# A change to a kernel

A Trainium2 kernel in raw Bass. Each change is traced through the code before it is run; then its result is given, and at the end why.

## The inputs

From the reference program:

~~~python
D_MODEL = 1024
BATCH = 1
SEQ = 256
DEPTH = 4
DEC_BATCH = 8
DEC_SEQ = 8
PAST_LEN = 2048
PAGE_SIZE = 128
F32 = jnp.float32
N_MIXERS = 3
N_A = (DEPTH + 2) // N_MIXERS
N_B = (DEPTH + 1) // N_MIXERS
N_C = DEPTH // N_MIXERS
EXPAND = 2
BRANCH = EXPAND * D_MODEL
CONV_W = 4
EPS = 1e-6
LRU_WIDTH = BRANCH
LRU_BLOCKS = 8
LRU_BLOCK = LRU_WIDTH // LRU_BLOCKS
LRU_C = 8.0
SSD_HEAD_DIM = 64
SSD_HEADS = BRANCH // SSD_HEAD_DIM
SSD_STATE = 128
SSD_GROUPS = 8
SSD_CONV_DIM = BRANCH + 2 * SSD_GROUPS * SSD_STATE
SSD_CHUNK = 128
HGRN_KEY_DIM = 128
HGRN_HEADS = BRANCH // HGRN_KEY_DIM
HGRN_VAL_DIM = BRANCH // HGRN_HEADS
HGRN_CHUNK = 16
N_MEM = 256
X_HEADS = 4
X_HEAD_DIM = D_MODEL // X_HEADS
kernel_name = 'hybrid_rglru_ssd_hgrn2_memxattn_step'
~~~

The reference program's inputs, by name, type and shape:

~~~text
x_prompt: float32 [1, 256, 1024]
x_sample: float32 [8, 8, 1024]
mem_prompt: float32 [1, 256, 1024]
state_rglru_conv: float32 [2, 8, 3, 2048]
state_rglru_h: float32 [2, 8, 2048]
state_ssd_conv: float32 [1, 8, 3, 4096]
state_ssd: float32 [1, 8, 32, 64, 128]
state_hgrn: float32 [1, 8, 16, 128, 128]
cache_mem_k: float32 [4, 8, 256, 4, 256]
cache_mem_v: float32 [4, 8, 256, 4, 256]
norm_g: float32 [4, 4, 1024]
mem_norm_g: float32 [4, 1024]
rg_w_in: float32 [2, 1024, 4096]
rg_conv_w: float32 [2, 4, 2048]
rg_conv_b: float32 [2, 2048]
rg_w_a: float32 [2, 8, 256, 256]
rg_b_a: float32 [2, 2048]
rg_w_x: float32 [2, 8, 256, 256]
rg_b_x: float32 [2, 2048]
rg_lambda: float32 [2, 2048]
rg_w_out: float32 [2, 2048, 1024]
ssd_w_in: float32 [1, 1024, 6176]
ssd_conv_w: float32 [1, 4, 4096]
ssd_conv_b: float32 [1, 4096]
ssd_dt_bias: float32 [1, 32]
ssd_a_log: float32 [1, 32]
ssd_d: float32 [1, 32]
ssd_norm_g: float32 [1, 2048]
ssd_w_out: float32 [1, 2048, 1024]
hg_w_in: float32 [1, 1024, 8192]
hg_lower_bounds: float32 [4, 2048]
hg_norm_g: float32 [1, 2048]
hg_w_out: float32 [1, 2048, 1024]
x_w_q: float32 [4, 1024, 1024]
x_w_k: float32 [4, 1024, 1024]
x_w_v: float32 [4, 1024, 1024]
x_w_o: float32 [4, 1024, 1024]
~~~

## The kernel

This version passes the check below. Parts that the changes do not touch are left out, as marked.

~~~python
from contextlib import ExitStack
import concourse.bass as bass
from concourse import mybir
F32 = mybir.dt.float32
F32R = mybir.dt.float32r
ALU = mybir.AluOpType
ACT = mybir.ActivationFunctionType
AX = mybir.AxisListType.X
P = 128
D = 1024
KD = D // P
BR = 2 * D
# ... lines 13 to 19 left out
XH = 4
EPS = 1e-6
GROUPS = 8
SEG = NL + 3
EXT = SEQ + 3 + NB * SEG
# ... lines 25 to 30 stand in the diff
SIG_SET = "sigmoid_and_others"
EXP_SET = "natural_log_exp_and_others"
MIX_UNITS, ATT_UNITS, OUT_UNITS = 8 * GROUPS, 32, 16
MIX_AT = [0, 96, 192, 304]
# ... lines 35 to 40 stand in the diff
    def enter(self, i, i0, per):
        self.i, self.i0, self.per, self.n0 = i, i0, per, self.n
    def leave(self, times):
        assert self.n == self.n0 + self.per, ("counted", self.n - self.n0, "stated", self.per)
        self.n, self.i = self.n0 + times * self.per, None
    def at(self, d=0):
        if self.i is None:
            return self.n + d
        return self.i * self.per + (self.n + d - self.i0 * self.per)
# ... lines 50 to 59 left out
def trunk(nc, A, OUT):
    with ExitStack() as ctx:
        def sb(name, shape, dt=F32):
            return ctx.enter_context(nc.sbuf_tensor(name, shape, dt))
# ... lines 64 to 83 left out
        def past(name, n):
            _, scale, base = shared.get(name, (name, 1, 0))
            if scale > 1:
                n = n * scale
            return S(name), (n + base if base else n)
        def S(name):
            name = shared.get(name, (name,))[0]
            if name not in sems:
                sems[name] = ctx.enter_context(nc.semaphore(name))
            return sems[name]
# ... lines 94 to 101 stand in the diff
        s_later = sb("s_later", [P, NS])
        s_block = sb("s_block", [P, NB])
        restart = sb("restart", [P, NT])
        par = sb("par", [P, 6, P])
        smallc = sb("smallc", [P, 512])
        rs = sb("rs", [P, NT])
        wdth, wdtl = sb("wdth", [P, KD, 32], F32R), sb("wdtl", [P, KD, 32], F32R)
        dmask = sb("dmask", [P, 72])
        with ExitStack() as layout:
            def lay(name, shape, dt=F32):
                return layout.enter_context(nc.sbuf_tensor(name, shape, dt))
            Oh16, Ol16 = lay("Oh16", [P, 16, NT], F32R), lay("Ol16", [P, 16, NT], F32R)
            hg_osq, hg_rs = lay("hg_osq", [P, 2, NT])[:], lay("hg_rs", [P, 2, NT])[:]
        Oh, Ol = sb("Oh", [P, KD, NT], F32R), sb("Ol", [P, KD, NT], F32R)
        WORK2 = 2 * KD * NT
        work2 = sb("work2", [P, WORK2])
        ug = sb("ug", [P, 2, 2, CV + 1], F32R)
        WORK = 15984
        work = sb("work", [P, WORK])
        ps = ctx.enter_context(nc.psum_tensor("ps", [P, 8, 512], F32))
        def carver(start, work=work, WORK=WORK):
            at = [start]
            def carve(*shape):
# ... lines 125 to 129 left out
                assert at[0] <= WORK, at[0]
# ... lines 131 to 137 left out
        Y, SQ = carve(KD, NT), carve(KD, NT)
# ... lines 139 to 143 left out
        landed = [S(f"w_landed{s}") for s in range(SLOTS)]
        hi_ready, lo_ready, used = S("w_hi_ready"), S("w_lo_ready"), S("w_used")
        def after(stage, i, i0, what):
            if stage == "hg":
                return MIX_AT[2] + 8 * (i - i0) + {"g": 2, "q": 4, "f": 6, "v": 8}[what]
            base = {("rg", 0): MIX_AT[0], ("rg", 8): MIX_AT[3], ("ssd", 0): MIX_AT[1]}[stage, i0]
            firsts = {"rg": {"u": 2, "g": 4, "r": 6}, "ssd": {"bc": 2, "x": 4, "z": 6}}[stage]
            later_ = {"rg": {"u": 0, "g": 2, "out": 4, "r": 6}, "ssd": {"bc": 0, "x": 2, "z": 4, "out": 6}}[stage]
# ... lines 152 to 169 left out
        def gates_of(wa, wx, g):
            def f(dst, q):
                h, k = q // 2, q % 2
                src = (wa, wx)[h].rearrange("g i (j c) -> (g i) j c", c=P)[bass.ds(g * 256 + k * P, P)]
                return dst[:, 2 * k:2 * k + 2, h * P:(h + 1) * P], src
            return f
        lam_e, lb_e, tmp32 = smallc[:, 352:384], smallc[:, 384:448], smallc[:, 448:512]
        hg_gt = sb("hg_gt", [P, 2, 40])
        hg_B, hg_A, hg_eA = sb("hg_B", [P, 4, 8])[:], sb("hg_A", [P, 4, 9])[:], sb("hg_eA", [P, 4, 9])[:]
        hg_eg, hg_en, hg_cur = sb("hg_eg", [P, 2, 8])[:], sb("hg_en", [P, 2, 8])[:], sb("hg_cur", [P, 3, 2])[:]
# ... lines 180 to 184 left out
        block = ctx.enter_context(nc.Block())
# ... lines 186 to 234 left out
        @block.sync
        def _(sp):
            blocks = Count()
            def put(load):
# ... lines 239 to 245 stand in the diff
                blocks.n += 1
            rows = [("norm_g", "l j (t c) -> (l j t) c", 0, 0), ("rg_conv_w", "l k (t c) -> (l k t) c", 1, 0),
                    ("rg_conv_b", "l (t c) -> (l t) c", 2, 0), ("rg_b_a", "l (t c) -> (l t) c", 2, 32),
                    ("rg_b_x", "l (t c) -> (l t) c", 2, 64), ("rg_lambda", "l (t c) -> (l t) c", 2, 96),
# ... lines 250 to 255 left out
            for name, how, tile, r0 in rows:
                src = A[name].rearrange(how, c=P)
                sp.dma_start(par_rows[r0:r0 + src.shape[0], tile, :], src).then_inc(S("in_par"), 16)
            with nc.allow_non_contiguous_dma(reason="32 values, spread over the partitions"):
                d = A["ssd_d"].rearrange("l (t h) -> l h t", h=2)
                for h in range(2):
                    sp.dma_start(dcol[64 * h:64 * h + 64, :], d[0:1, h, :].broadcast_to([64, 16])).then_inc(S("in_head"), 16)
            sp.dma_start(dtb, A["ssd_dt_bias"][0:1, :].broadcast_to([P, 32])).then_inc(S("in_head"), 16)
# ... lines 264 to 270 stand in the diff
                with sp.Fori(i0 + 2, i0 + GROUPS) as i:
                    blocks.enter(i, i0 + 2, 4)
                    body(i)
                    blocks.leave(GROUPS - 2)
            def rg_store(l, i):
                c0 = (i - 8 * l) * 256
                cols = bass.ds(c0, 256)
                sp.wait_ge(*past("rg_so_ready", i + 1))
                flat = rg_so.rearrange("p t c -> p (t c)")
                for o, n, r in ((OUT["rgc_p"][l, 0, :, cols], 3, 0),
                                (OUT["rgc_s"][l].rearrange("b k c -> (b k) c")[:, cols], 24, 3),
                                (OUT["rgh_p"][l, :, cols], 1, 27), (OUT["rgh_s"][l, :, cols], 8, 28)):
                    sp.dma_start(o, flat[r:r + n, :]).then_inc(S("rg_stored"), 16)
            def rg(l):
                i0 = 8 * l
                wa, wx = A["rg_w_a"][l], A["rg_w_x"][l]
                def hist(i):
                    cols = bass.ds((i - i0) * 256, 256)
                    if i0 or not first(i) or i > 0:
                        sp.wait_ge(*past("rg_ht_full", i))
                    flat = rg_hist.rearrange("p t c -> p (t c)")
                    sp.dma_start(flat[0:24, :], A["state_rglru_conv"][l].rearrange("b k c -> (b k) c")[:, cols]).then_inc(S("rg_hist_in"), 16)
                    sp.dma_start(flat[24:32, :], A["state_rglru_h"][l][:, cols]).then_inc(S("rg_hist_in"), 16)
                def body(i):
                    c0 = (i - i0) * 256
                    put(cols_of(w_rg(l), c0))
                    put(cols_of(w_rg(l), c0 + BR))
                    if not (first(i) and i == i0):
                        hist(i)
                        put(rows_of(A["rg_w_out"][l], c0 - 256))
                    put(gates_of(wa, wx, i - i0))
                    if first(i) and i == i0:
                        sp.wait_ge(*past("h_ready", KD * (1 if l == 0 else 10)))
                        hist(i)
                    elif not first(i):
# ... lines 306 to 313 stand in the diff
                sq = OUT["ss_p"][0, 0].rearrange("(g t h) p n -> g (h p) t n", t=2, h=2)
                def one(v, i):
                    return v[bass.ds(i, 1)]
# ... lines 317 to 321 left out
                def store(i):
                    sp.wait_ge(*past("sd_so_ready", i + 1))
                    sp.wait_ge(*past("sd_sf_read", i + 1))
                    for t in range(2):
                        sp.dma_start(one(so, i)[0, t], sd_s0[:, t]).then_inc(S("sd_stored"), 16)
                    sp.dma_start(one(sq, i)[0], sd_sf).then_inc(S("sd_stored"), 16)
                    flat = sd_so.rearrange("p t c -> p (t c)")
                    for c0, n, at in ((BR + i * P, P, 0), (BR + 1024 + i * P, P, P), (i * 256, 256, 256)):
                        sp.dma_start(OUT["sc_p"][0, 0][:, bass.ds(c0, n)], flat[0:3, at:at + n]).then_inc(S("sd_so_out"), 16)
                        sp.dma_start(OUT["sc_s"][0].rearrange("b k c -> (b k) c")[:, bass.ds(c0, n)], flat[3:27, at:at + n]).then_inc(S("sd_so_out"), 16)
# ... lines 332 to 337 left out
                def body(i):
# ... lines 339 to 342 left out
                    if not first(i):
                        store(i - 2)
# ... lines 345 to 351 left out
                    else:
                        put(rows_of(A["ssd_w_out"][0], i * 256 - 256))
                two_peeled(0, body)
# ... lines 355 to 361 stand in the diff
                sq = OUT["hs_p"][0, 0].rearrange("(g t) k v -> g k t v", t=2)
                def load(i):
                    if not first(i) or i > 0:
# ... lines 365 to 367 left out
                def store(i):
                    sp.wait_ge(*past("hg_sn_read", i * 4 + 4))
                    sp.wait_ge(*past("hg_sf_read", i * 2 + 2))
                    for t in range(2):
                        sp.dma_start(so[bass.ds(i, 1)][0, t], hg_s0[:, t]).then_inc(S("hg_stored"), 16)
                    sp.dma_start(sq[bass.ds(i, 1)][0], hg_sf).then_inc(S("hg_stored"), 16)
                def body(i):
                    put(cols_of(w_hg, i * 256 + 3 * BR))
                    put(cols_of(w_hg, i * 256))
                    if not first(i):
                        store(i - 2)
# ... lines 379 to 386 left out
                for c in range(4):
                    for kc in range(2):
                        put(cols_of(w[kc * D:(kc + 1) * D, :], c * 256))
                    if c == 0:
                        store(6)
# ... lines 392 to 401 stand in the diff
                seen = layer * 2 * NB * 2
                def cache(n):
                    b, half = n % 16 // 2, n % 2
                    src = A["cache_mem_k" if n < 16 else "cache_mem_v"][layer, b, half * P:(half + 1) * P].rearrange("m h d -> m (h d)")
                    if n >= 4 or layer:
                        sp.wait_ge(*past("at_kb_used", seen + n - 3))
                    sp.dma_start(at_kb[n % 4], src).then_inc(S(f"at_kb_in{n % 4}"), 16)
                for h in range(4):
                    put(cols_of(A["x_w_q"][layer], h * 256))
                sp.wait_ge(*past("at_area", layer + 1))
                for n in range(4):
                    cache(n)
                sp.wait_ge(*past("at_v_ready", layer * XH + XH))
                sp.dma_start(OUT["mv"][layer, 0].rearrange("(a p) h d -> p a (h d)", p=P), at_v).then_inc(S("at_v_out"), 16)
                for h in range(4):
# ... lines 417 to 430 stand in the diff
            sp.wait_ge(*past("out_y", 32))
            sp.wait_ge(*past("rg_stored", 2 * GROUPS * 64))
            sp.wait_ge(*past("sd_stored", GROUPS * 48))
# ... lines 434 to 439 left out
        def _(pe):
            units = Count()
            fresh = []
            def halves(n=1):
                pe.wait_ge(hi_ready, units.at(n))
                pe.wait_ge(lo_ready, units.at(n))
# ... lines 446 to 466 stand in the diff
                for q in range(4):
                    t = 4 * half + q
                    wait_read(t)
                    for k in range(2):
                        mm = three(ps[:, bank(t), 0:NT], (half, 4 * k + q), Oh[:, k, :], Ol[:, k, :], k == 0, k == 1)
# ... lines 472 to 474 left out
            def sum_squares(n, bank, width=NT):
                for k in range(KD):
                    pe.wait_ge(*past("sq_ready", n * KD + k + 1))
                    mm = pe.matmul(ps[:, bank, 0:width], ones[:], SQ[:, k, 0:width], start=(k == 0), stop=(k == KD - 1))
# ... lines 479 to 484 left out
            for n, tiles in enumerate(items):
# ... lines 486 to 493 left out
                for j, tile in enumerate(tiles):
# ... lines 495 to 500 left out
            def rg(l):
# ... lines 502 to 534 left out
                def take_ri(i):
                    pe.wait_ge(*past("rg_u_ready", i + 1))
                    if not (first(i) and i == i0):
                        pe.wait_ge(*past("y_added", y_count(i - 1, 8)))
                    for m in range(2):
                        pe.wait_ge(hi_ready, units.at(1))
# ... lines 541 to 551 stand in the diff
                take_gate(i0)
                take_ri(i0)
                with pe.Fori(i0 + 1, i0 + GROUPS) as i:
                    units.enter(i, i0 + 1, 8)
# ... lines 556 to 559 left out
                    units.leave(GROUPS - 1)
                take_out(i0 + 7, 1)
            def ssd():
                pe.wait_ge(*past("h_ready", 4 * KD))
                pe.wait_ge(*past("sd_wdt", 1))
                for T in range(3):
                    t0 = (0, P, NT - P)[T]
                    for k in range(KD):
                        for n, (x, w) in enumerate(((Hh, wdth), (Hh, wdtl), (Hl, wdth))):
                            mm = pe.matmul(ps[:, 0, 32 * T:32 * T + 32], x[:, k, t0:t0 + P], w[:, k, :],
# ... lines 570 to 590 left out
                def take_x(i, half):
                    if half == 0 and not (first(i) and i == 0):
                        pe.wait_ge(*past("sd_in_ready", i))
                    project(2 + half, half)
# ... lines 595 to 615 left out
                def dta(T, h, n, rows=slice(0, P)):
                    return sd_tc[rows, 1, T, h:h + 1].broadcast_to([rows.stop - rows.start, n])
                sm = slice(64, P)
                def mix2(i):
                    for T, bank, read in ((0, 4, "sd_xt_read"), (1, 5, "sd_xs_read")):
                        pe.wait_ge(*past(read, i + 1))
                        for h in range(4):
                            mm = pe.matmul(ps[:, bank, h * P:(h + 1) * P], dta(T, h, P), upper[:], start=True, stop=True)
# ... lines 624 to 637 left out
                def mix3(i):
                    pe.wait_ge(*past("sd_s0_in", i * 32 + 32))
                    for n, read in enumerate(("sd_seg0_ready", "sd_seg1_ready", "sd_seg2_ready", "sd_eo_read")):
# ... lines 641 to 652 left out
                    for t in range(2):
# ... lines 654 to 658 left out
                        bank = 5 + t
                        pe.matmul(ps[:, bank, 320:448], sd_s1[:, t, :], sd_f[:, 1, P:2 * P], start=True, stop=True)
                        for j in range(2):
                            h = 2 * t + j
                            rows = slice(64 * j, 64 * j + 64)
                            for T in range(2):
                                pe.matmul(ps[rows, bank, T * P:(T + 1) * P], sd_xt[:, T, h, :], sd_e[:, T, h, :], start=True, stop=True)
                            pe.matmul(ps[rows, bank, 256:320], sd_xt[sm, 2, h, :], sd_e[sm, 2, h, 0:64], start=True, stop=True)
                        for b in range(NB):
                            c = SEQ + NL * b
                            mm = pe.matmul(ps[:, bank, 448 + NL * b:456 + NL * b], sd_st[:, t, b, :], sd_f[:, 1, c:c + NL], start=True, stop=True)
                        mm.then_inc(S(f"sd_y{t}_full"), 1)
                    for n, (bank, read) in enumerate(((7, None), (4, "sd_sf_read"), (5, "sd_y0_read"), (6, "sd_y1_read"))):
                        t, half = n // 2, n % 2
# ... lines 673 to 675 left out
                        pe.matmul(ps[:, bank, :], xw, sd_bm[sm, 4 * half:4 * half + 4, :].rearrange("p b n -> p (b n)"), start=True, stop=True).then_inc(S(f"sd_sn{n}_full"), 1)
# ... lines 677 to 701 left out
                with pe.Fori(1, GROUPS) as i:
                    units.enter(i, 1, 8)
# ... lines 704 to 712 left out
                    units.leave(GROUPS - 1)
# ... lines 714 to 718 left out
            def hg():
# ... lines 720 to 744 left out
                def gain(i, h, half):
                    if h == 0 and half == 0:
# ... lines 747 to 749 left out
                    else:
                        pe.wait_ge(*past("hg_sn_read", i * 4 + (2 * h + half)))
                    v = hg_vm[64:P, 4 * half:4 * half + 4, h * P:(h + 1) * P]
# ... lines 753 to 777 left out
                def body(i, mixed):
# ... lines 779 to 791 left out
                    pe.wait_ge(*past("hg_g_read", i + 1))
                    project(0, 0)
                    project(1, 1)
                    if mixed:
# ... lines 796 to 807 stand in the diff
                    turn_and_score(i, 1)
                    states(i, 1)
                    outputs(i, 1)
                body(0, False)
                with pe.Fori(1, GROUPS) as i:
                    units.enter(i, 1, 8)
                    body(i, True)
                    units.leave(GROUPS - 1)
# ... lines 816 to 830 left out
            def attention(L):
# ... lines 832 to 837 left out
                def turn_memory(h):
# ... lines 839 to 843 left out
                    for c in range(2):
                        t = 2 * (h % XH) + c
                        for a in range(2):
                            src = (at_kt if h < XH else at_vt)[:, t, a * P:(a + 1) * P]
                            mm = pe.transpose(ps[:, 4 + h % 2, 256 * a + P * c:256 * a + P * (c + 1)], src, ident[:])
# ... lines 849 to 875 left out
                def cache_scores(n):
# ... lines 877 to 880 left out
                    rows = slice(32 * (b % 4), 32 * (b % 4) + 32)
                    for c in range(KD):
                        mm = pe.matmul(ps[rows, 7, at:at + P], at_qz[:, b, c, :], at_kbt[:, n % 2, c, :], start=(c == 0), stop=(c == KD - 1))
# ... lines 884 to 923 left out
                for n in range(16):
                    b, a = n // 2, n % 2
                    pe.wait_ge(*past(f"at_kb_in{n % 4}", 16 * (8 * L + 4 + n // 4 + 1)))
                    rows, at = slice(32 * (b % 4), 32 * (b % 4) + 32), 256 * (b // 4)
                    for h in range(XH):
                        mm = pe.matmul(ps[rows, 7, at:at + 256], at_ptz[:, a, b, h, :], at_kb[n % 4][:, h * 256:(h + 1) * 256],
# ... lines 930 to 944 left out
            rg(0)
            attention(0)
            ssd()
            attention(1)
            hg()
            attention(2)
            rg(1)
            attention(3)
            for k in range(KD):
                pe.wait_ge(*past("x_ready", 2 * DEPTH * KD + k + 1))
                for a in range(3):
                    t0 = (0, P, NT - P)[a]
                    mm = pe.transpose(ps[:, k, a * P:(a + 1) * P], X[:, k, t0:t0 + P], ident[:])
                mm.then_inc(S("yt_full"), 1)
        @block.gpsimd
        def _(pool):
            steps = Chain(pool, S("pool_steps"))
            def mask(out, pattern, base, mult, op, src=None):
                steps.did(pool.affine_select(out=out, in_=out if src is None else src, pattern=pattern, compare_op=op,
                                             fill=0.0, base=base, channel_multiplier=mult))
# ... lines 965 to 971 stand in the diff
            steps.sync()
            mask(ident[:], [[-1, P]], 0, 1, ALU.is_equal)
            mask(upper[:], [[1, P]], 0, -1, ALU.is_ge)
# ... lines 975 to 985 left out
            v = restart[:, 0:SEQ].rearrange("p (c t) -> p c t", t=16)
            steps.did(pool.memset(v[:, :, 0:1], 0.0))
            v = restart[:, SEQ:NT].rearrange("p (c t) -> p c t", t=8)
# ... lines 989 to 1005 stand in the diff
            nx = Count()
            def split():
                n = nx.n
                slot, half = n // 2 % SLOTS, n % 2
                if nx.i is None:
# ... lines 1011 to 1022 stand in the diff
                    src(k)
                    act.activation(SQ[:, k, 0:sq_width[0]], sq_src[0][:, k], ACT.Square).then_inc(S("sq_ready"), 1)
            sq_width, sq_src = [NT], [None]
            def square(src, wait, width=NT):
                sq_width[0], sq_src[0] = width, src
                squares(0, wait)
            def root(n, bank, width=NT):
                act.wait_ge(*past("ssq_full", n + 1))
                act.wait_ge(*past("rs_used", n)) if n else None
                steps.did(act.activation(rs[:, 0:width], ps[:, bank, 0:width], ACT.Ln, bias=eps_c, scale=1.0 / D))
                steps.sync()
                act.activation(rs[:, 0:width], rs[:, 0:width], ACT.Exp, scale=-0.5).then_inc(S("rs_ready"), 1)
            def high(n):
                for k in range(KD):
                    act.wait_ge(*past("h_full", KD * n + k + 1))
                    w = NMEM if n % 3 == 1 else NT
                    src = memh if n % 3 == 1 else Y
                    act.activation(Hh[:, k, 0:w], src[:, k, 0:w], ACT.Copy).then_inc(S("h_high"), 1)
# ... lines 1041 to 1054 left out
            high(0)
            def rg(l):
                i0 = 8 * l
                def at(i, what):
                    return after("rg", i, i0, what)
                def enter(i):
# ... lines 1061 to 1065 left out
                    steps.did(act.activation(rg_in[:, :, 3:SC], ps[:, 0:2, 0:SEQ], ACT.Copy))
                    act.activation(samples(rg_in, SC)[:, :, :, 3:SEG], ps[:, 0:2, SEQ:NT].rearrange("p t (b s) -> p t b s", b=NB), ACT.Copy).then_inc(S("rg_u_in"), 1)
                    upto(at(n0, "g") + 1)
                    act.wait_ge(used, at(i, "g"))
# ... lines 1070 to 1073 left out
                    act.activation(ug[:, 0, :, 0:CV], rg_u[:, :, 0:CV], ACT.Copy).then_inc(S("rg_u_high"), 1)
                def gates(i, last):
# ... lines 1076 to 1078 left out
                    act.wait_ge(used, at(i, "r") - 1)
                    for j in range(2):
                        steps.did(act.activation(rg_r[:, j, 0:CV], ps[:, 4 + j, 0:CV], ACT.Sigmoid, bias=rg_cur[:, 5, j:j + 1]))
                    act.wait_ge(used, at(i, "r"))
                    upto(r0 + 2)
                    for j in range(2):
                        ins = act.activation(rg_i[:, j, 0:CV], ps[:, 6 + j, 0:CV], ACT.Sigmoid, bias=rg_cur[:, 6, j:j + 1])
# ... lines 1086 to 1090 left out
                    for j in range(2):
                        steps.did(act.activation(rg_t[:, j, 0:CV], rg_r[:, j, 0:CV], ACT.Tanh, scale=rg_cur[:, 8, j:j + 1]))
                    act.preload_act_table_set(EXP_SET)
                    if not last:
                        upto(r0 + 3)
                    for j in range(2):
                        steps.did(act.activation(rg_a[:, j, 0:CV], rg_r[:, j, 0:CV], ACT.Exp, scale=rg_cur[:, 7, j:j + 1]))
                    steps.sync()
                    act.activation(rg_r[:, :, 0:CV], rg_a[:, :, 0:CV], ACT.Square).then_inc(S("rg_a_ready"), 1)
                    if not last:
                        upto(r0 + 4)
                    act.wait_ge(*past("rg_v_ready", i + 1))
                    steps.did(act.activation(rg_t[:, :, 0:CV], rg_t[:, :, 0:CV], ACT.Ln, bias=tiny_c))
                    steps.sync()
                    act.activation(rg_t[:, :, 0:CV], rg_t[:, :, 0:CV], ACT.Exp, scale=0.5).then_inc(S("rg_root"), 1)
                    act.preload_act_table_set(SIG_SET)
                    if not last:
                        upto(r0 + 5)
                    act.wait_ge(*past("rg_o_done", i + 1))
                    if not (first(i) and i == i0):
                        act.wait_ge(used, at(i, "out"))
                    act.activation(Oh[:, 0:2, :], rg_o, ACT.Copy).then_inc(S("rg_o_high"), 1)
                    upto(r0 + (2 if last else 6))
                act.preload_act_table_set(SIG_SET)
                enter(i0)
                gates(i0, False)
                with act.Fori(i0 + 1, i0 + 7) as i:
                    nx.enter(i, i0 + 1, 8)
                    steps.count.enter(i, i0 + 1, RG_STEPS)
                    enter(i)
                    gates(i, False)
                    nx.leave(6)
                    steps.count.leave(6)
                enter(i0 + 7)
                gates(i0 + 7, True)
            def ssd():
                at = lambda i, what: after("ssd", i, 0, what)
                act.wait_ge(*past("in_wdt", 16))
                act.activation(wdth[:], wdt[:], ACT.Copy).then_inc(S("sd_wdt_high"), 1)
# ... lines 1130 to 1135 left out
                steps.did(act.activation(w[:, 2, 0:64], ps[:, 1, 0:64], ACT.Copy))
                steps.did(act.activation(w[64:P, 2, 64:96], ps[64:P, 1, 64:96], ACT.Copy))
# ... lines 1138 to 1140 left out
                def take_in(i):
                    act.wait_ge(used, at(i, "x"))
                    if not (first(i) and i == 0):
                        act.wait_ge(*past("sd_in_read", i))
                    steps.did(act.activation(sd_in[:, :, 3:SC], ps[:, 0:4, 0:SEQ], ACT.Copy))
                    act.activation(samples(sd_in, SC)[:, :, :, 3:SEG], ps[:, 0:4, SEQ:NT].rearrange("p t (b s) -> p t b s", b=NB), ACT.Copy).then_inc(S("sd_in_ready"), 1)
                def enter(i):
# ... lines 1148 to 1153 left out
                    act.wait_ge(used, at(i, "z"))
# ... lines 1155 to 1161 left out
                def mix(i, last):
                    n0 = i if first(i) else 1
                    if last:
# ... lines 1165 to 1171 left out
                    act.activation(sd_bt[:, 0:2, :], ps[:, 6, 0:256].rearrange("p (a n) -> p a n", a=2), ACT.Copy).then_inc(S("sd_bt_read"), 1)
                    upto(left[2])
                    for T in range(3):
                        act.wait_ge(*past(f"sd_seg{T}_ready", i + 1))
                        rows, w = (slice(0, P), P) if T < 2 else (slice(64, P), 64)
                        ins = act.activation(sd_e[rows, T, :, 0:w], sd_e[rows, T, :, 0:w], ACT.Exp)
# ... lines 1178 to 1181 left out
                    for n in range(4):
                        act.wait_ge(*past(f"sd_st{n}_full", i + 1))
                        act.activation(sd_st[:, n // 2, 4 * (n % 2):4 * (n % 2) + 4, :], ps[:, 4 + n, :].rearrange("p (b c) -> p b c", b=4), ACT.Copy).then_inc(S(f"sd_st{n}_read"), 1)
                    act.wait_ge(*past("sd_sf_full", i + 1))
                    act.activation(sd_s1, ps[:, 4, 0:256].rearrange("p (t c) -> p t c", t=2), ACT.Copy).then_inc(S("sd_s1_read"), 1)
# ... lines 1187 to 1189 left out
                    act.activation(sd_sf, ps[:, 4, 256:512].rearrange("p (t c) -> p t c", t=2), ACT.Copy).then_inc(S("sd_sf_read"), 1)
                    if not last:
# ... lines 1192 to 1201 left out
                    if not (first(i) and i == 0):
                        act.wait_ge(used, at(i, "out"))
                    act.activation(Oh[:, 0:2, :], sd_y, ACT.Copy).then_inc(S("sd_o_high"), 1)
                enter(0)
                mix(0, False)
                with act.Fori(1, 7) as i:
                    nx.enter(i, 1, 8)
# ... lines 1209 to 1211 left out
                    nx.leave(6)
# ... lines 1213 to 1215 left out
            def hg():
                at = lambda i, what: after("hg", i, 0, what)
                def mix(i, h):
                    act.wait_ge(*past("hg_s1_full", i * 2 + (h + 1)))
                    act.activation(hg_s1[:, h, :], ps[:, 5, 384:512], ACT.Copy).then_inc(S("hg_s1_read"), 1)
# ... lines 1221 to 1229 left out
                def body(i, mixed):
                    b = MIX_AT[2] + 8 * (1 if not first(i) else i)
# ... lines 1232 to 1239 left out
                    act.wait_ge(used, at(i, "g"))
# ... lines 1241 to 1243 left out
                    act.wait_ge(used, at(i, "q"))
# ... lines 1245 to 1248 left out
                    act.wait_ge(used, at(i, "f"))
# ... lines 1250 to 1265 left out
                    act.wait_ge(used, at(i, "v"))
                    steps.did(act.activation(hg_v[:, 0:2, :], ps[:, 2, :].rearrange("p (a n) -> p a n", a=2), ACT.Copy))
                    act.activation(hg_v[:, 2, :], ps[:, 3, 0:256], ACT.Copy).then_inc(S("hg_v_read"), 1)
# ... lines 1269 to 1271 left out
                with act.Fori(1, GROUPS) as i:
                    nx.enter(i, 1, 8)
                    steps.count.enter(i, 1, HG_STEPS)
                    body(i, True)
                    nx.leave(GROUPS - 1)
# ... lines 1277 to 1285 left out
            def attention(L):
                a0 = ATT_AT[L]
                act.preload_act_table_set(EXP_SET)
                high(3 * L + 1)
                def take(n):
                    act.wait_ge(used, a0 + n + 1)
                    out = at_kt[:, n, :] if n < KD else at_vt[:, n - KD, 0:NMEM]
                    act.activation(out, ps[:, n % 4, 0:NMEM], ACT.Copy).then_inc(S("at_kvt_ready"), 1)
# ... lines 1294 to 1317 left out
                high(3 * L + 2)
# ... lines 1319 to 1321 left out
                for n in range(16):
# ... lines 1323 to 1325 left out
                    act.activation(at_kbt[:, n % 2, 0:4, :], ps[:, 4, :].rearrange("p (c m) -> p c m", c=4), ACT.Copy).then_inc(S("at_kbt0_ready"), 1)
# ... lines 1327 to 1344 left out
                act.activation(at_so, ps[:, 7, :].rearrange("p (a c) -> p a c", a=2), ACT.Copy).then_inc(S("at_so_ready"), 1)
                act.wait_ge(*past("at_o_whole", L + 1))
                act.activation(Oh[:, 0:KD, :], at_q, ACT.Copy).then_inc(S("at_o_high"), 1)
                for t in range(KD):
                    upto(a0 + 24 + t + 2)
                    act.wait_ge(used, a0 + 24 + t + 1)
                    act.activation(Y[:, t], ps[:, t % 4, 0:NT], ACT.Copy).then_inc(S("at_y_ready"), 1)
# ... lines 1352 to 1355 left out
                if L < DEPTH - 1:
                    x_squares(2 * L + 1)
                    root(5 + 4 * L, 7)
                    high(3 * L + 3)
            rg(0)
            attention(0)
            ssd()
            attention(1)
            hg()
            attention(2)
            rg(1)
            attention(3)
        @block.vector
        def _(dve):
# ... lines 1370 to 1373 left out
            MUL, ADD, SUB, MAX, MIN = ALU.mult, ALU.add, ALU.subtract, ALU.max, ALU.min
            def copy(out, src):
                return ts(out, src, 1.0, None, MUL)
# ... lines 1377 to 1398 left out
            def normal(n, root, src, g, dst=None, width=NT):
                dst = Y if dst is None else dst
                for k in range(KD):
                    if root is None:
                        ins = ts(dst[:, k, 0:width], src[:, k, 0:width], g(k), None, MUL)
                    else:
                        if k == 0:
                            wait("rs_ready", root + 1)
                        ins = stt(dst[:, k, 0:width], src[:, k, 0:width], g(k), rs[:, 0:width], MUL, MUL)
# ... lines 1408 to 1411 left out
                for k in range(KD):
                    wait("h_high", KD * n + k + 1)
                    tt(Hl[:, k, 0:width], dst[:, k, 0:width], Hh[:, k, 0:width].bitcast(F32), SUB).then_inc(S("h_ready"), 1)
# ... lines 1415 to 1430 left out
            for k in range(KD):
                bank = (2 + k) % 8
                wait("pro_full", 3 + k)
                did(copy(X[:, k, 0:SEQ], ps[:, bank, 0:SEQ]))
                copy(X[:, k, SEQ:NT], ps[:, bank, 320:384]).then_inc(S("x_ready"), 1)
# ... lines 1436 to 1481 left out
            def add_out(n, out_count):
                for s in range(8):
# ... lines 1484 to 1486 left out
                    else:
                        dve.wait_ge(used, n - 1 + h)
                    t = 2 * q + h
                    tt(Y[:, t], Y[:, t], ps[:, 4 + q, 0:NT], ADD).then_inc(S("y_added"), 1)
            def rg(l):
                i0 = 8 * l
                outs = 0 if l == 0 else 2 * 6 * GROUPS
                def finish(i):
                    n = (i - i0) * 8 + ((MIX_AT[0] if l == 0 else MIX_AT[3]) + (8 if first(i) else 12))
# ... lines 1496 to 1500 left out
                def body(i, whole):
# ... lines 1502 to 1510 left out
                    for j in range(2):
                        did(ts(rg_u[:, j, 0:CV], rg_in[:, j, 0:CV], rg_cur[:, 0, j:j + 1], rg_cur[:, 4, j:j + 1], MUL, ADD))
                    for k in range(1, 4):
                        sync()
                        for j in range(2):
                            ins = stt(rg_u[:, j, 0:CV], rg_in[:, j, k:k + CV], rg_cur[:, k, j:j + 1], rg_u[:, j, 0:CV], MUL, ADD)
# ... lines 1517 to 1523 left out
                    tt(ug[:, 1, :, 0:CV], rg_u[:, :, 0:CV], ug[:, 0, :, 0:CV].bitcast(F32), SUB).then_inc(S("rg_u_ready"), 1)
# ... lines 1525 to 1529 left out
                    did(tt(rg_i[:, :, 0:CV], rg_i[:, :, 0:CV], rg_u[:, :, 0:CV], MUL))
                    wait("rg_a_ready", i + 1)
                    stt(rg_t[:, :, 0:CV], rg_r[:, :, 0:CV], 1.0, rg_t[:, :, 0:CV], ADD, MUL).then_inc(S("rg_v_ready"), 1)
                    wait("rg_root", i + 1)
                    sync()
                    did(tt(rg_i[:, :, 0:CV], rg_i[:, :, 0:CV], rg_t[:, :, 0:CV], MUL))
# ... lines 1536 to 1541 left out
                    for j in range(2):
                        did(dve.tensor_tensor_scan(rg_r[:, j, 0:CV], rg_a[:, j, 0:CV], rg_i[:, j, 0:CV], 0.0, MUL, ADD))
# ... lines 1544 to 1550 left out
                last = i0 + 7
# ... lines 1552 to 1554 left out
                for t in (rg_r, rg_a, rg_i):
                    did(dve.memset(t[:, :, CV:EXT], 0.0))
                body(i0, False)
                with dve.Fori(i0 + 1, i0 + GROUPS) as i:
# ... lines 1559 to 1561 left out
                finish(last)
            def ssd():
# ... lines 1564 to 1567 left out
                did(dve.memset(sd_c[:, :, CV:EXT], 0.0))
# ... lines 1569 to 1590 left out
                def finish(i, last):
                    n = i * 8 + (MIX_AT[1] + (8 if last else 14))
# ... lines 1593 to 1598 left out
                def enter(i, whole):
# ... lines 1600 to 1613 left out
                    for j in range(4):
                        did(ts(sd_c[:, j, 0:CV], sd_in[:, j, 0:CV], sd_cur[:, 0, j:j + 1], sd_cur[:, 4, j:j + 1], MUL, ADD))
                    for k in range(1, 4):
                        sync()
                        for j in range(4):
                            ins = stt(sd_c[:, j, 0:CV], sd_in[:, j, k:k + CV], sd_cur[:, k, j:j + 1], sd_c[:, j, 0:CV], MUL, ADD)
# ... lines 1620 to 1632 left out
                def mix(i, last=False):
# ... lines 1634 to 1644 left out
                    for T, bank in ((0, 4), (1, 5)):
                        wait(f"sd_seg{T}_full", i + 1)
                        for h in range(4):
                            ins = ts(sd_e[:, T, h, :], ps[:, bank, h * P:(h + 1) * P], sd_tc[:, 2, T, h:h + 1], 0.0, SUB, MIN)
# ... lines 1649 to 1681 left out
                    for n, bank in enumerate((7, 4, 5, 6)):
                        t, half = n // 2, n % 2
                        s0 = sd_s0[:, t, 4 * half:4 * half + 4, :]
                        did(tt(s0, s0, wide(sd_eo[:, t, 192 + 4 * half:196 + 4 * half], P), MUL))
                        wait(f"sd_sn{n}_full", i + 1)
                        sync()
                        tt(s0, s0, ps[:, bank, :].rearrange("p (b n) -> p b n", b=4), ADD).then_inc(S(f"sd_sn{n}_read"), 1)
# ... lines 1689 to 1711 left out
            def hg():
# ... lines 1713 to 1716 left out
                def head(i, h):
# ... lines 1718 to 1732 left out
                    for half in range(2):
                        s0 = hg_s0[:, h, 4 * half:4 * half + 4, :]
                        did(tt(s0, s0, wide(hg_eg[:, h, 4 * half:4 * half + 4], P), MUL))
                        wait("hg_sn_full", i * 4 + (2 * h + half + 1))
# ... lines 1737 to 1819 left out
                for t in range(KD):
                    dve.wait_ge(used, OUT_AT + 4 * (t // 2) + 3 + t % 2)
                    copy(Y[:, t], ps[:, t % 4, 0:NT]).then_inc(S("y_added"), 1)
            def attention(L):
# ... lines 1824 to 1843 left out
                for t in range(KD):
                    dve.wait_ge(used, ATT_AT[L] + 16 + t + 1)
# ... lines 1846 to 1963 left out
~~~

## The check

Each version is built for the chip and then run in the instruction-level simulator with its race detector on. The run must end, and the outputs must be finite and agree with the reference within bounds. A version can fail by a data race, a semaphore race, a deadlock, NaN or inf, wrong values, a read of memory that it has not written, or a refusal by the build. The simulator fills memory that was never written with NaN and refuses most reads of bytes that still belong to an earlier tile.

## Change 1, to the kernel above

~~~diff
--- before.py
+++ after.py
@@ -25,6 +25,7 @@
 CV = EXT - 3
 SC = SEQ + 3
 SLOTS = 4
+HALVES = 4
 RG_STEPS, SSD_STEPS, HG_STEPS = 9, 3, 8
 RG_DVE, SSD_DVE, HG_DVE = 21, 49, 33
 TINY = 2.0 ** -60
@@ -35,6 +36,9 @@
 OUT_AT = 256
 ATT_AT = [64, 160, 272, 368]
 N_UNITS = 400
+def tiles_of(n):
+    gates = any(a <= n < a + MIX_UNITS for a in (MIX_AT[0], MIX_AT[3])) and n % 8 in (4, 5)
+    return 4 if gates else 8
 class Count:
     def __init__(self, n=0):
         self.n, self.i = n, None
@@ -94,8 +98,10 @@
         X = sb("X", [P, KD, NT])
         Hh, Hl = sb("Hh", [P, KD, NT], F32R), sb("Hl", [P, KD, NT], F32R)
         memn = sb("memn", [P, KD, NMEM])
+        with ExitStack() as layout:
+            wl = layout.enter_context(nc.sbuf_tensor("wl", [P, SLOTS, 8, 256], F32R))
         raw = sb("raw", [P, SLOTS, 8, 256])
-        wh, wl = sb("wh", [P, 2, 8, P], F32R), sb("wl", [P, 2, 8, P], F32R)
+        wh = sb("wh", [P, HALVES, 8, P], F32R)
         ident, ones, upper = sb("ident", [P, P]), sb("ones", [P, P]), sb("upper", [P, P])
         later = sb("later", [P, P])
         s_causal = sb("s_causal", [P, NS])
@@ -239,7 +245,7 @@
                 m = blocks.n
                 slot = m % SLOTS
                 if m >= SLOTS:
-                    sp.wait_ge(lo_ready, blocks.at() * 2 - 2 * (SLOTS - 1))
+                    sp.wait_ge(used, blocks.at() * 2 - 2 * (SLOTS - 1))
                 for q in (1, 2, 3, 0):
                     dst, src = load(raw[:, slot], q)
                     sp.dma_start(dst, src).then_inc(landed[slot], 16)
@@ -264,7 +270,6 @@
             sp.dma_start(alog, A["ssd_a_log"][0:1, :].broadcast_to([P, 32])).then_inc(S("in_head"), 16)
             for j in range(2):
                 sp.dma_start(mem_rows[:, j, :], A["mem_prompt"][0, j * P:(j + 1) * P, :]).then_inc(S("in_mem"), 16)
-            sp.wait_ge(*past("raw_clear", 1))
             def two_peeled(i0, body):
                 body(i0)
                 body(i0 + 1)
@@ -306,8 +311,10 @@
                         rg_store(l, i - 2)
                 two_peeled(i0, body)
                 put(rows_of(A["rg_w_out"][l], 7 * 256))
-                rg_store(l, i0 + 6)
-                rg_store(l, i0 + 7)
+                def last():
+                    rg_store(l, i0 + 6)
+                    rg_store(l, i0 + 7)
+                return last
             def ssd():
                 st = A["state_ssd"][0].rearrange("b (g t h) p n -> g t (h p) b n", t=2, h=2)
                 so = OUT["ss_s"][0].rearrange("b (g t h) p n -> g t (h p) b n", t=2, h=2)
@@ -355,7 +362,7 @@
                 put(rows_of(A["ssd_w_out"][0], 7 * 256))
                 store(6)
                 load(7)
-                store(7)
+                return lambda: store(7)
             def hg():
                 st = A["state_hgrn"][0].rearrange("b (g t) k v -> g t k b v", t=2)
                 so = OUT["hs_s"][0].rearrange("b (g t) k v -> g t k b v", t=2)
@@ -392,10 +399,12 @@
                         load(7)
                     if c == 1:
                         store(7)
-            def attention(layer):
+            def attention(layer, stores=None):
                 for name in ("x_w_k", "x_w_v"):
                     for h in range(XH):
                         put(cols_of(A[name][layer], h * 256))
+                        if stores and name == "x_w_k" and h == 1:
+                            stores()
                         if name == "x_w_v":
                             sp.wait_ge(*past("at_k_ready", layer * XH + h + 1))
                             sp.dma_start(OUT["mk"][layer, 0, :, h, :].rearrange("(a p) d -> p a d", p=P), at_k[:, h % 2]).then_inc(S(f"at_k_out{h % 2}"), 16)
@@ -417,14 +426,11 @@
                     put(cols_of(A["x_w_o"][layer], h * 256))
                 for n in range(4, 32):
                     cache(n)
-            rg(0)
-            attention(0)
-            ssd()
-            attention(1)
+            attention(0, rg(0))
+            attention(1, ssd())
             hg()
             attention(2)
-            rg(1)
-            attention(3)
+            attention(3, rg(1))
             sp.wait_ge(*past("y_ready", 1))
             sp.dma_start(OUT["y_p"][0].rearrange("(a p) d -> p a d", p=P), x_rows[:, 0:2, :]).then_inc(S("out_y"), 16)
             sp.dma_start(OUT["y_s"].rearrange("b l d -> (b l) d"), x_rows[64:128, 2, :]).then_inc(S("out_y"), 16)
@@ -446,21 +452,27 @@
             def done(mm, n=1):
                 mm.then_inc(used, n)
                 units.n += n
+            def high(half, j):
+                assert units.n % 2 == half
+                return wh[:, units.n % HALVES, j]
+            def low(half, j):
+                assert units.n % 2 == half
+                return wl[:, units.n // 2 % SLOTS, j, half * P:(half + 1) * P]
             def three(out, wi, mh, ml, start, stop):
-                pe.matmul(out, wh[:, wi[0], wi[1]], mh, start=start, stop=False)
-                pe.matmul(out, wh[:, wi[0], wi[1]], ml, start=False, stop=False)
-                return pe.matmul(out, wl[:, wi[0], wi[1]], mh, start=False, stop=stop)
+                pe.matmul(out, high(*wi), mh, start=start, stop=False)
+                pe.matmul(out, high(*wi), ml, start=False, stop=False)
+                return pe.matmul(out, low(*wi), mh, start=False, stop=stop)
             def project(bank, half, mh=Hh, ml=Hl, n=NT):
                 pe.wait_ge(hi_ready, units.at(1))
                 for k in range(8):
                     if fresh:
                         pe.wait_ge(*past("h_ready", fresh[0] + k + 1))
-                    pe.matmul(ps[:, bank, 0:n], wh[:, half, k], mh[:, k, 0:n], start=(k == 0), stop=False)
-                    pe.matmul(ps[:, bank, 0:n], wh[:, half, k], ml[:, k, 0:n], start=False, stop=False)
+                    pe.matmul(ps[:, bank, 0:n], high(half, k), mh[:, k, 0:n], start=(k == 0), stop=False)
+                    pe.matmul(ps[:, bank, 0:n], high(half, k), ml[:, k, 0:n], start=False, stop=False)
                 fresh.clear()
                 pe.wait_ge(lo_ready, units.at(1))
                 for k in range(8):
-                    mm = pe.matmul(ps[:, bank, 0:n], wl[:, half, k], mh[:, k, 0:n], start=False, stop=(k == 7))
+                    mm = pe.matmul(ps[:, bank, 0:n], low(half, k), mh[:, k, 0:n], start=False, stop=(k == 7))
                 done(mm)
             def project_rows(half, tiles, bank, wait_read):
                 halves()
@@ -541,11 +553,11 @@
                         for j in range(2):
                             for k in range(2):
                                 for part in range(2):
-                                    pe.matmul(ps[:, 4 + 2 * m + j, 0:CV], wh[:, m, 2 * k + j], ug[:, part, k, 0:CV], start=(k == 0 and part == 0), stop=False)
+                                    pe.matmul(ps[:, 4 + 2 * m + j, 0:CV], high(m, 2 * k + j), ug[:, part, k, 0:CV], start=(k == 0 and part == 0), stop=False)
                         pe.wait_ge(lo_ready, units.at(1))
                         for j in range(2):
                             for k in range(2):
-                                mm = pe.matmul(ps[:, 4 + 2 * m + j, 0:CV], wl[:, m, 2 * k + j], ug[:, 0, k, 0:CV], start=False, stop=(k == 1))
+                                mm = pe.matmul(ps[:, 4 + 2 * m + j, 0:CV], low(m, 2 * k + j), ug[:, 0, k, 0:CV], start=False, stop=(k == 1))
                         done(mm)
                 fresh.append(KD * (0 if l == 0 else 9))
                 take_u(i0)
@@ -796,12 +808,15 @@
                         sums(i - 1)
                     pe.wait_ge(*past("hg_q_read", i + 1))
                     halves(2)
+                    first_half, slot = units.n % HALVES, units.n // 2 % SLOTS
+                    both = lambda k: wh[:, first_half:first_half + 2, k, :]
+                    rest_of = lambda k: wl[:, slot, k, :].rearrange("p (h c) -> p h c", h=2)
                     for T in range(3):
                         t0 = (0, P, NT - P)[T]
                         out = ps[:, 2 + T // 2, 256 * (T % 2):256 * (T % 2) + 256]
                         for k in range(KD):
-                            for n, (x, w) in enumerate(((Hh, wh), (Hh, wl), (Hl, wh))):
-                                mm = pe.matmul(out, x[:, k, t0:t0 + P], w[:, :, k, :], start=(k == 0 and n == 0), stop=(k == KD - 1 and n == 2))
+                            for n, (x, w) in enumerate(((Hh, both), (Hh, rest_of), (Hl, both))):
+                                mm = pe.matmul(out, x[:, k, t0:t0 + P], w(k), start=(k == 0 and n == 0), stop=(k == KD - 1 and n == 2))
                     done(mm, 2)
                 def rest(i):
                     outputs(i, 0)
@@ -965,7 +980,6 @@
                 steps.sync()
             steps.did(pool.memset(eps_c, EPS))
             steps.did(pool.memset(tiny_c, TINY))
-            pool.memset(raw[:, 2, 4:8, :], 0.0).then_inc(S("raw_clear"), 1)
             for t in (ones, ident, upper, later, s_causal, s_later, s_block, dmask):
                 steps.did(pool.memset(t[:], 1.0))
             steps.did(pool.memset(restart[:], 1.0))
@@ -989,17 +1003,22 @@
             steps.did(pool.memset(v[:, :, 0:1], 0.0))
             steps.sync()
             pool.memset(smallc[:, 3:4], 0.0).then_inc(S("consts"), 1)
-            def low(n, slot, half, peeled):
-                pool.wait_ge(hi_ready, n + 1)
-                if not peeled:
-                    pool.wait_ge(used, n - 1)
-                src = raw[:, slot, :, half * P:(half + 1) * P]
-                pool.tensor_tensor(wl[:, half], src, wh[:, half].bitcast(F32), ALU.subtract).then_inc(lo_ready, 1)
+            def low(r, n, rows):
+                slot, half = n // 2, n % 2
+                pool.wait_ge(hi_ready, r * 8 + n + 1)
+                src = raw[:, slot, 0:rows, half * P:(half + 1) * P]
+                out = wl[:, slot, 0:rows, half * P:(half + 1) * P]
+                pool.tensor_tensor(out, src, wh[:, n % HALVES, 0:rows].bitcast(F32), ALU.subtract).then_inc(lo_ready, 1)
+            def rounds(u0, u1):
+                with pool.Fori(u0 // 8, u1 // 8) as r:
+                    for n in range(8):
+                        low(r, n, tiles_of(u0 + n))
             for n in range(8):
-                low(n, n // 2, n % 2, n < 2)
-            with pool.Fori(1, N_UNITS // 8) as r:
-                for n in range(8):
-                    low(r * 8 + n, n // 2, n % 2, False)
+                low(0, n, tiles_of(n))
+            rounds(8, MIX_UNITS)
+            rounds(MIX_UNITS, MIX_AT[3])
+            rounds(MIX_AT[3], MIX_AT[3] + MIX_UNITS)
+            rounds(MIX_AT[3] + MIX_UNITS, N_UNITS)
         @block.scalar
         def _(act):
             steps = Chain(act, S("act_steps"))
@@ -1011,12 +1030,13 @@
                     act.wait_ge(landed[slot], 64 * (n // 8 + 1))
                 else:
                     act.wait_ge(landed[slot], (nx.i + (n // 8 + 1 - nx.i0)) * 64)
-                if n >= 2:
-                    act.wait_ge(used, nx.at(-1))
-                act.activation(wh[:, half], raw[:, slot, :, half * P:(half + 1) * P], ACT.Copy).then_inc(hi_ready, 1)
+                if n >= HALVES:
+                    act.wait_ge(used, nx.at(1 - HALVES))
+                rows = tiles_of(n)
+                act.activation(wh[:, n % HALVES, 0:rows], raw[:, slot, 0:rows, half * P:(half + 1) * P], ACT.Copy).then_inc(hi_ready, 1)
                 nx.n += 1
             def upto(n):
-                while nx.n < min(n, N_UNITS):
+                while nx.n < min(n + HALVES - 2, N_UNITS):
                     split()
             def squares(n, src, k0=0):
                 for k in range(KD):
~~~

### Trace

1. The diff, in order.
 - Constants: `HALVES = 4`; `tiles_of(n)` gives 4 for gate units and 8 otherwise.
 - SBUF: `wl` becomes [P,4,8,256] F32R in a closed `layout` stack, then `raw` is allocated; `wh` becomes [P,4,8,128].
 - SP `put`: the wait moves from `lo_ready` to `used`.
 - SP: the `raw_clear` wait goes.
 - SP: the last `rg_store` pair and ssd `store(7)` become closures, called after the second `x_w_k` block.
 - PE: `high`/`low` index `wh` by `units.n % 4`, and `wl` by slot and column half.
 - PE rg gates use `high`/`low`.
 - PE hg v uses `both`/`rest_of`.
 - Pool: the `raw_clear` memset goes; `low` loses its `used` wait and runs in `rounds`.
 - Act: `split` waits `used` at `1 - HALVES` and copies `rows` tiles; `upto` runs two units further.

2. Space. `raw` is 4*8*256*4 = 32768 bytes per partition. Before, `wh` + `wl` were 8192 + 8192; after, `wh` is 16384. `wl` is released before `raw` is allocated and has the same size, so `raw` takes its bytes. The total stays at 49152. The same closed-stack aliasing carries `Oh16` over `Oh`/`Ol` and `Ol16` over `work2`, so `wl[:, s]` and `raw[:, s]` are meant to be the same bytes.

3. Is the in-place subtraction sound? Pool reads `raw[:, slot, 0:rows, half]` and writes the same elements of `wl`. The access patterns are identical, so each element is read before its own write. Core k serves its own 16 partitions, so no other core touches those bytes. Act must have finished reading that half: `pool.wait_ge(hi_ready, r * 8 + n + 1)` covers it, because the increment sits on Act's copy of unit n. Act's copy of the other half uses disjoint columns. GpSimd touches only SBUF here.

4. Who writes each name before it is read? DMA writes `raw`; Act and Pool read `raw`; Pool writes `wl`; PE reads `wl` after `lo_ready`. Half 1 of `raw` is not touched by half 0's `wl` write. For a gate block the DMA fills only tiles 0..3 (`2 * k:2 * k + 2`, k = 0, 1), while tiles 4..7 keep old bytes. Act and Pool now take `rows = 4`, and PE uses `2 * k + j` ≤ 3. Nothing reads tiles 4..7, which is what the removed memset protected.

5. Does `tiles_of` name the right units? rg SP puts are u, g, gates for the first trip: blocks 0, 1, 2, so gates are units 4, 5. Second trip: u block 3, g 4, out 5, gates 6, so units 12, 13. Third: gates block 10, units 20, 21. Last: units 60, 61, and out at 62, 63. All gate units are 4 or 5 mod 8. Layer 1 starts at 304, a multiple of 8, so its gates are 308, 309 up to 364, 365. This closes the index.

6. Reload of a slot. Block m overwrites block m-4, whose units are 2m-8 and 2m-7. `used` ≥ 2m-6 means both are done. Block 4 waits for 2, block 32 for 58, block 199 for 392. PE marks a unit done only on a matmul after `lo_ready`, so Act and Pool are also finished with the slot. The Trainium skill's TensorE page says matmuls complete in program order, so a count on the last matmul covers the earlier ones.

7. Pool lost `used, n - 1`. May it overwrite a `wl` slot that PE still reads? Its `hi_ready` wait implies that Act saw `landed`, which implies SP's `used` wait for the old block. The chain is complete.

8. Reuse of `wh[n % 4]`. Act waits `used` ≥ n-3, so unit n-4 is done. n = 4 waits for 1; n = 65 waits for 62. Pool's read of the old half is covered, since PE waited for `lo_ready` before finishing that unit. In loops `nx.at(-3)` is `i*8 + n - 3 - i0*8`, right on every trip because 8 is a multiple of 4.

9. Pool rounds: [8,64) gives r = 1..7, [64,304) r = 8..37, [304,368) r = 38..45, [368,400) r = 46..49. With round 0 that is 400 increments. Each range has a uniform `tiles_of` pattern, so tracing with `u0 + n` is valid. The Act rg loop now starts two units later: `upto(r0 + 6)` gives 14 rather than 12. Six trips of 8 end at 62, inside [0,64); `nx.leave` still counts 8.

10. Can the longer lookahead deadlock? The old `upto(n)` ended on unit n-1 and waited for `used` ≥ n-2. The new one ends on unit n+1 and waits for `used` ≥ (n+1)-3 = n-2, the same. What is new is that Act needs the block of unit n+1 landed sooner. At the start, before PE has used anything, Act can reach only `upto(2)`, hence units 0..3. SP puts blocks 0..2 before `h_ready`, so no cycle arises there. For rg(1), 304..307 likewise precede the wait.

11. End of rg: `upto(r0 + 2)` with r0 taken as 62 now wants units 64, 65, block 32. Would SP be stuck in `rg_store`? The stores have moved behind blocks 32 and 33, so block 32 waits only for `used` ≥ 58. Ssd is alike: a lookahead to block 80 has only `store(6)` and `load(7)` in front; `store(6)` depends on trip 6, and `load(7)`'s wait lines are left out. Hg puts units 256..259 before `store(6)`, and `store(7)` follows unit 263.

12. Attention: SP waits on `at_k_ready` h+1 between v puts, and on `at_area` and `at_v_ready` before `x_w_o`. Act wants those blocks two units earlier. Some `upto` calls and the producers of these semaphores are left out, so this cannot be traced fully. By the printed `upto(a0 + 24 + t + 2)` pattern, the block for v head h+1 would be wanted while taking unit 7+2h, well after the two units (2h, 2h+1) that feed head h. No cycle shows.

13. Moved stores: does a reader lose its data? The store DMA was asynchronous before, so any overwriter had to wait on its completion semaphore, and that count still comes from the same DMAs in the same relative order. `attention(0, rg(0))` evaluates `rg(0)` first, so the puts keep their order.

14. PE hg v: units 8i+6 and 8i+7, so `first_half` = 2 and `slot` = 3. `both(k)` is [P,2,128] and `rest_of(k)` is 256 contiguous columns split as 2 by 128 in the same order, as the old operand was shaped. The slice 2:4 stays within `wh`, and `halves(2)` waits for both units. `high` and `low` assert the parity of `units.n`; gates call `done` once per m, so m matches.

15. The riskiest new access is Pool writing `wl` over live `raw` bytes. It closes on `pool.wait_ge(hi_ready, r * 8 + n + 1)` with `sp.wait_ge(used, blocks.at() * 2 - 2 * (SLOTS - 1))`. What remains is the lookahead against SP waits in attention, on lines left out. The forecast is that the version passes, with deadlock the likeliest alternative.

Verdict before the run: it passes the check (chance of passing: 85 in 100).

### Result

The version passed the check. It also gave the right result on a Trainium2 chip.

## Why change 1 passed

A near version read memory that it had not written, or went out of bounds:

~~~text
RuntimeError: Attempt to read data for sbuf tensor raw (id: 11) accessed memory that's potentially conflicting with
  - wl (line 99, 
~~~

From that version to this one (the hunks that bear on the fault; 4 others are left out):

~~~diff
--- before.py
+++ after.py
@@ -37,4 +37,7 @@
 ATT_AT = [64, 160, 272, 368]
 N_UNITS = 400
+def tiles_of(n):
+    gates = any(a <= n < a + MIX_UNITS for a in (MIX_AT[0], MIX_AT[3])) and n % 8 in (4, 5)
+    return 4 if gates else 8
 class Count:
     def __init__(self, n=0):
@@ -268,5 +271,4 @@
             for j in range(2):
                 sp.dma_start(mem_rows[:, j, :], A["mem_prompt"][0, j * P:(j + 1) * P, :]).then_inc(S("in_mem"), 16)
-            sp.wait_ge(*past("raw_clear", 1))
             def two_peeled(i0, body):
                 body(i0)
@@ -978,5 +981,4 @@
             steps.did(pool.memset(eps_c, EPS))
             steps.did(pool.memset(tiny_c, TINY))
-            pool.memset(raw[:, 2, 4:8, :], 0.0).then_inc(S("raw_clear"), 1)
             for t in (ones, ident, upper, later, s_causal, s_later, s_block, dmask):
                 steps.did(pool.memset(t[:], 1.0))
@@ -1002,14 +1004,20 @@
             steps.sync()
             pool.memset(smallc[:, 3:4], 0.0).then_inc(S("consts"), 1)
-            def low(n, slot, half):
-                pool.wait_ge(hi_ready, n + 1)
-                src = raw[:, slot, :, half * P:(half + 1) * P]
-                out = wl[:, slot, :, half * P:(half + 1) * P]
-                pool.tensor_tensor(out, src, wh[:, (2 * slot + half) % HALVES].bitcast(F32), ALU.subtract).then_inc(lo_ready, 1)
+            def low(r, n, rows):
+                slot, half = n // 2, n % 2
+                pool.wait_ge(hi_ready, r * 8 + n + 1)
+                src = raw[:, slot, 0:rows, half * P:(half + 1) * P]
+                out = wl[:, slot, 0:rows, half * P:(half + 1) * P]
+                pool.tensor_tensor(out, src, wh[:, n % HALVES, 0:rows].bitcast(F32), ALU.subtract).then_inc(lo_ready, 1)
+            def rounds(u0, u1):
+                with pool.Fori(u0 // 8, u1 // 8) as r:
+                    for n in range(8):
+                        low(r, n, tiles_of(u0 + n))
             for n in range(8):
-                low(n, n // 2, n % 2)
-            with pool.Fori(1, N_UNITS // 8) as r:
-                for n in range(8):
-                    low(r * 8 + n, n // 2, n % 2)
+                low(0, n, tiles_of(n))
+            rounds(8, MIX_UNITS)
+            rounds(MIX_UNITS, MIX_AT[3])
+            rounds(MIX_AT[3], MIX_AT[3] + MIX_UNITS)
+            rounds(MIX_AT[3] + MIX_UNITS, N_UNITS)
         @block.scalar
         def _(act):
@@ -1025,5 +1033,6 @@
                 if n >= HALVES:
                     act.wait_ge(used, nx.at(1 - HALVES))
-                act.activation(wh[:, n % HALVES], raw[:, slot, :, half * P:(half + 1) * P], ACT.Copy).then_inc(hi_ready, 1)
+                rows = tiles_of(n)
+                act.activation(wh[:, n % HALVES, 0:rows], raw[:, slot, 0:rows, half * P:(half + 1) * P], ACT.Copy).then_inc(hi_ready, 1)
                 nx.n += 1
             def upto(n):
~~~

The riskiest point is the gate blocks, now that `raw` and `wl` share bytes. `gates_of` fills only tiles 0 to 3 of a slot, and every gate block falls in slot 2 (blocks 2, 6, 10). The near version still copied and subtracted all eight tiles: `raw[:, slot, :, half * P:(half + 1) * P]`. Its kept `raw_clear` memset covers block 2, but Pool then writes tiles 4 to 7 of that slot as `wl`. At block 6 (units 12, 13) the DMA renews only tiles 0 to 3, so tiles 4 to 7 still belong to `wl` when they are read as `raw`. The message names `raw` and `wl` but no index, so block 6 as the first such read is likely.

The rule is the checker's, stated under the check and in the message: most reads of bytes belonging to another tensor are refused. `rows = tiles_of(n)` on Act and `0:rows` on Pool keep both reads on tiles the DMA has just written, so the memset is no longer needed. The TensorEngine reads only `2 * k + j`, at most 3. In the kernel before the change `wl` had its own bytes, and `raw_clear` covered the tiles never loaded.

Whole-slot reuse is kept right by `sp.wait_ge(used, blocks.at() * 2 - 2 * (SLOTS - 1))`.

The trace in hindsight. The forecast was right. Step 4 decided it, together with step 5: gate blocks load tiles 0 to 3 only, Act and Pool read `rows = 4`, and `tiles_of` matches units 4, 5, 12, 13 up to 60, 61 and 308 to 365. Step 6 closes the reload on `used`.

Step 9's 14 and step 11's 62 take r0 from left-out lines. Step 12 extends one printed `upto` pattern to calls not printed, and step 13 infers the overwriters' waits. The run ended with right values, which settles the deadlock doubt of steps 10 to 12 for this version. The trace named no second fault.

To carry over. When a result buffer is laid over its input buffer, check any load that fills only part of a slot: every later read of the input must stay within the part just loaded or on bytes that still belong to the input, since a one-time clear does not outlast the first in-place write over the cleared bytes.
